# A change to a kernel

A Trainium2 kernel in raw Bass. Each change is traced through the code before it is run; then its result is given, and at the end why.

## The inputs

From the reference program:

~~~python
D_MODEL = 1024
BATCH = 1
SEQ = 512
DEPTH = 1
PLE_DIM = 256
EPS = 1e-6
GLA_HEADS = 4
GLA_DK = D_MODEL // 2 // GLA_HEADS
GLA_DV = D_MODEL // GLA_HEADS
GLA_RANK = 16
GLA_TAU = 16.0
GLA_CHUNK = 64
GLA_QK_W = GLA_HEADS * GLA_DK
GLA_V_W = GLA_HEADS * GLA_DV
ATT_GROUPS = ((128, 1), (512, 4), (2048, 16))
ATT_HEADS_PER_GROUP = 4
ATT_HEAD_DIM = 128
N_ATT_GROUPS = len(ATT_GROUPS)
N_ATT_HEADS = N_ATT_GROUPS * ATT_HEADS_PER_GROUP
ATT_W = ATT_HEADS_PER_GROUP * ATT_HEAD_DIM
ATT_BLOCK = 128
REL_BUCKETS = 32
REL_MAX_DIST = 2048
D_FF = 4 * D_MODEL
NEG_INF = -1e30
SPLIT_SIZES = (GLA_QK_W, GLA_QK_W, GLA_V_W, GLA_V_W, GLA_RANK,
               N_ATT_GROUPS * 3 * ATT_W, 2 * D_MODEL)
IN_COLS = sum(SPLIT_SIZES)
DEPTH_2 = 2
CHUNK = 64
A_HEADS = 4
A_WIDTH = D_MODEL
A_HEAD_DIM = A_WIDTH // A_HEADS
CONV_WIDTH = 4
B_HEADS = 8
B_WIDTH = D_MODEL
B_HEAD_DIM = B_WIDTH // B_HEADS
SB_BLOCK = 128
POOL_WINDOWS = (2, 4, 8, 16)
C_GROUPS = len(POOL_WINDOWS)
def setup_inputs(seed=0):
    out = dict(first_inputs(seed))
    for name, value in second_inputs(seed + 1).items():
        if name != "x":
            out[name + "_2"] = value
    return out
def setup_inputs(seed=0):
    import zlib
    import numpy as np
    out = dict(_drawn_inputs(seed))
    spreads = {}
    factors = {'ln1': 2.82,
     'b_a': 2.754,
     'gla_gn': 5.937,
     'ln3': 200.0,
     'post_norm_g_2': 2.889,
     'bias_i_2': 64.0,
     'head_norm_g_2': 4.201,
     'ln2': 7.067,
     'p': 3.075,
     'w_pp': 3.098,
     'w_pg': 4.45}
    for name, (base, spread) in spreads.items():
        noise = np.random.default_rng([zlib.crc32(name.encode()), seed]).standard_normal(out[name].shape)
        drawn = base * np.exp(spread * noise) if base else spread * noise
        out[name] = __import__('jax').numpy.asarray(drawn.astype(out[name].dtype))
    for name, factor in factors.items():
        out[name] = (out[name] * factor).astype(out[name].dtype)
    return out
~~~

## The kernel

This version passes the check below. Parts that the changes do not touch are left out, as marked.

~~~python
from contextlib import ExitStack
import numpy as np
import concourse.bass as bass
from concourse import mybir
F32 = mybir.dt.float32
F32R = mybir.dt.float32r
U32 = mybir.dt.uint32
ACT = mybir.ActivationFunctionType
ALU = mybir.AluOpType
AX = mybir.AxisListType.X
P = 128
SEQ = 512
MT = SEQ // P
D = 1024
KD = D // P
NCOL = 512
RING = 8
# ... lines 18 to 23 left out
REL_BUCKETS, REL_MAX_DIST = 32, 2048
D_FF, PLE = 4 * D, 256
LSTM_HEADS, LSTM_HD, CONV = 4, 256, 4
LO_AT = 32
SB_HEADS = 8
# ... lines 29 to 33 left out
KEYS = (2 * P, P, P)
REPS = P // ATT_HEADS
def bucket_one_hot():
    out = np.zeros((REL_BUCKETS + 1, sum(DIAG)), np.float32)
    half = REL_BUCKETS // 2
    for g, (window, dil) in enumerate(ATT_GROUPS):
        for e in range(DIAG[g]):
            steps = (2 * P - 1 - e) if g == 0 else (P - 1 - e)
            ok = 0 <= steps <= P if g < 2 else steps >= 0 and steps % 4 == 0
            row = REL_BUCKETS
            if ok:
# ... lines 45 to 47 left out
                row = dist if dist < half else min(far, REL_BUCKETS - 1)
            out[row, DIAG_AT[g] + e] = 1.0
    return out
def pool_edges():
    t = np.arange(POOL_PAD) + 1
    return np.stack([w / np.minimum(t, w) for w in POOL_WINDOWS]).astype(np.float32)
class Slab:
# ... lines 55 to 60 stand in the diff
    slabs = []
    def slab(name, w, col, row=0, rows=D, banks=MT):
        slabs.append(Slab(name, [w[row + k * P:row + (k + 1) * P, col:col + NCOL] for k in range(rows // P)], banks))
    def narrow(w, col):
        return [w[b * 512:(b + 1) * 512, col:col + P].rearrange("(k p) c -> p k c", p=P) for b in range(2)]
    w_in, w_ab, w_c = W["w_in"], W["w_in_ab_2"], W["w_in_c_2"]
# ... lines 67 to 122 left out
    for i in range(2):
        slab("even_out1", W["w_out_ab_2"], i * NCOL, row=D)
# ... lines 125 to 128 left out
    def pool_mix(g):
        slab("pool_mix", W["pool_w_2"], 0, row=g * NCOL, rows=NCOL)
    pool_in(0)
# ... lines 132 to 142 stand in the diff
        s.at, s.first, s.bank0, s.used0, s.end = at, first, bank0, used0, bank0 + s.banks
        s.need = []
        for c in range(s.banks):
            b = s.phys(c)
            s.need.append(filled[b])
# ... lines 148 to 154 stand in the diff
    by_name = {}
    for s in slabs:
        by_name.setdefault(s.name, []).append(s)
    blocks = [(s, j) for s in slabs for j in range(s.n)]
    n_blocks = len(blocks)
    ctx = ExitStack()
    with ctx:
        def sb(name, shape, dt=F32):
            return ctx.enter_context(nc.sbuf_tensor(name, shape, dt))
        def sem(name):
            return ctx.enter_context(nc.semaphore(name))
        w_raw = sb("w_raw", [P, RING, NCOL])
        w_hi = sb("w_hi", [P, RING, NCOL], F32R)
        w_lo = sb("w_lo", [P, RING, NCOL], F32R)
# ... lines 169 to 187 left out
        stat = sb("stat", [P, 16])
# ... lines 189 to 203 left out
        proj = ctx.enter_context(nc.psum_tensor("proj", [P, 4, 512], F32))
        work = ctx.enter_context(nc.psum_tensor("work", [P, 4, 512], F32))
# ... lines 206 to 226 left out
        squares = view(12288, 16, NCOL)
# ... lines 228 to 250 left out
        lstm_v, k_wa = view(8192, MT, LSTM_HEADS * (LSTM_HD + 1)), view(12304, MT, D)
        lstm_c = view(16400, 2 * LSTM_HEADS, LSTM_HD + 1)
        lstm_s, lstm_w = view(18456, 4, SEQ), view(20504, 2, SEQ)
        row = {k: view(16400 + i * SEQ, SEQ)[0:LSTM_HEADS, :] for i, k in enumerate(
# ... lines 255 to 263 left out
        sb_v, sb_o = [view(12288, MT, SEQ), view(14336, MT, SEQ)], view(0, MT, D)
        sb_l, sb_at = view(16384, 2, SEQ), view(17408, 2, SEQ)
        sb_gate = view(12288, MT, SEQ)
        y, y_gain = view(8192, MT, D), view(0, MT, D)
        post_row = [view(16384, D), view(17408, D)]
# ... lines 269 to 276 left out
        hi_ready, lo_ready = sem("hi_ready"), sem("lo_ready")
        block_used = sem("block_used")
        proj_full, proj_free = sem("proj_full"), sem("proj_free")
        act_hi_ready, act_ready = sem("act_hi_ready"), sem("act_ready")
        aux_hi_ready, aux_ready = sem("aux_hi_ready"), sem("aux_ready")
        turned = sem("turned")
        vec_step, act_step, pool_step = sem("vec_step"), sem("act_step"), sem("pool_step")
# ... lines 284 to 287 left out
        sums_ready, sums_added, root_ready = sem("sums_ready"), sem("sums_added"), sem("root_ready")
# ... lines 289 to 293 left out
        x_final, x_half = sem("x_final"), sem("x_half")
# ... lines 295 to 319 left out
        lstm_gated, ya_ready = sem("lstm_gated"), sem("ya_ready")
        sb_z_full, sb_abs, sb_l1, sb_t, sb_a = sem("sb_z_full"), sem("sb_abs"), sem("sb_l1"), sem("sb_t"), sem("sb_a")
        sb_at_full, sb_at_ready, sb_o_full, sb_o_copied = sem("sb_at_full"), sem("sb_at_ready"), sem("sb_o_full"), sem("sb_o_copied")
# ... lines 323 to 328 stand in the diff
            for name, n in fills:
                out_[name] = at
                at += n
            return out_
        ACT_AT = counted([("ln1", 8), ("gla", 8), ("mix", 8), ("ln2", 8), ("ln3", 8), ("pre0", 8), ("yb", 8),
                          ("pre1", 8), ("mixa", 8)])
        AUX_AT = counted([("att", 4), ("mlp", 4 * (D_FF // NCOL)), ("p", 2), ("ya", 8), ("pool", 16), ("mixb", 8)])
        TURN_AT = counted([("ln1", 8), ("gla", 8), ("ln2", 8), ("p", 2), ("ln3", 8), ("pre0", 8), ("ya", 8), ("yb", 8),
# ... lines 337 to 346 left out
        def end(name, which=-1):
            return by_name[name][which].end
        def aux(tile):
            hi, lo = (aux0_hi, aux0_lo) if tile < 4 else (aux1_hi, aux1_lo)
            return hi[:, tile % 4, :], lo[:, tile % 4, :]
        def tile_of(pair):
            return {"act": lambda k: (act_hi[:, k, :], act_lo[:, k, :]), "aux0": aux, "aux1": lambda k: aux(k + 4),
# ... lines 354 to 360 stand in the diff
        SB_UNITS = SB_HEADS * MT
        SB_STEPS = SB_UNITS + 2
        def spread(group, n):
            todo = [(s, j) for s in group for j in range(s.n)]
            return [todo[len(todo) * i // n:len(todo) * (i + 1) // n] for i in range(n)]
        beside = spread(slabs[by_name["sb_q"][1].at:by_name["even_out0"][1].at + 1], SB_STEPS + 1)
        heads_beside = spread(by_name["lstm_v"], LSTM_HEADS + 1)
# ... lines 368 to 374 left out
        LOOP_SLABS = slabs[first_up.at:first_up.at + 6]
# ... lines 376 to 380 left out
        def _(sp):
            def load(b, src):
                if b >= RING:
                    sp.wait_ge(lo_ready, b - RING + 1)
                sp.dma_start(w_raw[:, b % RING, :] if len(src.shape) == 2 else
                             w_raw[:, b % RING, :].rearrange("p (k c) -> p k c", c=P), src)\
                  .then_inc(raw_loaded[b % RING], 16)
            def load_x(m):
                sp.dma_start(x[:, m, :], W["x"][0, m * P:(m + 1) * P, :]).then_inc(x_loaded[m], 16)
# ... lines 390 to 412 left out
            for dst, src in loads:
                sp.dma_start(dst, src).then_inc(params_loaded, 16)
            at = 1
            while at < len(slabs):
                s = slabs[at]
                if s is first_up:
                    g0 = 2
                    with sp.Fori(0, LOOP_TURNS) as i:
                        b = s.first
                        for t in range(2):
                            for k in range(KD):
                                sp.wait_ge(lo_ready, i * LOOP_BLOCKS + (b - RING + 1))
                                sp.dma_start(w_raw[:, b % RING, :], W["w_mlp1"][
                                    k * P:(k + 1) * P, bass.ds(i * (2 * NCOL) + (g0 + t) * NCOL, NCOL)])\
                                  .then_inc(raw_loaded[b % RING], 16)
                                b += 1
                            for c in range(2):
                                for k in range(4):
                                    sp.wait_ge(lo_ready, i * LOOP_BLOCKS + (b - RING + 1))
                                    sp.dma_start(w_raw[:, b % RING, :], W["w_mlp2"][
                                        bass.ds(i * (2 * NCOL) + (g0 + t - 1) * NCOL + k * P, P),
                                        c * NCOL:(c + 1) * NCOL]).then_inc(raw_loaded[b % RING], 16)
                                    b += 1
                    at += LOOP_TURNS * len(LOOP_SLABS)
                    continue
# ... lines 438 to 447 stand in the diff
            def step(ins):
                steps[0] += 1
                ins.then_inc(pool_step, 1)
                pool.wait_ge(pool_step, steps[0])
# ... lines 452 to 482 left out
        def _(act):
            steps = [0]
            def step(ins):
                steps[0] += 1
                ins.then_inc(act_step, 1)
                act.wait_ge(act_step, steps[0])
# ... lines 489 to 494 left out
            def prepare(end_):
                while prepared[0] < end_:
                    w_hi_of(prepared[0])
                    prepared[0] += 1
            def ahead(s):
                until = s
                while until.at + 1 < len(slabs) and (until is s or until.n == 0):
                    until = slabs[until.at + 1]
                prepare(s.first + s.n)
                prepare(min(until.first + until.n, s.first + s.n + RING - 2))
            def bank(s, c):
                act.wait_ge(proj_full, s.bank0 + c + 1)
                return proj[:, s.phys(c), :]
            def fill_hi(pair, base, n, turn=None, gain=None, src=None, ready=None, after=0, k0=0, beside=None):
                if after:
                    act.wait_ge(proj_full, after)
                sem_, tile = (act_hi_ready, tile_of(pair)) if pair == "act" else (aux_hi_ready, tile_of(pair))
                for k in range(k0, n):
                    hi, _ = tile(k)
                    if turn is not None:
                        act.wait_ge(turned, turn + k + 1)
                        if gain is None:
                            act.copy(hi, work[:, k % 4, :]).then_inc(sem_, 1)
                        else:
                            act.activation(hi, work[:, k % 4, :], ACT.Copy, scale=cols[:, gain + k:gain + k + 1])\
                               .then_inc(sem_, 1)
                    else:
                        act.wait_ge(ready[0], ready[1](k))
                        act.copy(hi, src[:, k, :]).then_inc(sem_, 1)
                    if beside and k >= 3:
                        prepare(beside.first + beside.n + k - 2)
# ... lines 526 to 534 left out
            def sum_squares(src, m, half, what=0, scratch=None):
                col = (what * 2 + half) * MT + m
                return act.activation(squares[:, col if scratch is None else scratch, :], src[:, m, half * NCOL:(half + 1) * NCOL], ACT.Square,
                                      accum_out=stat[:, col:col + 1])
# ... lines 539 to 550 left out
            def sqrt_table():
                act.preload_act_table_set("sqrt_and_others")
            def mean_part(col, own):
                return act.activation(root[:, own], stat[:, col], ACT.Identity, bias=eps_col[:, 0:1], scale=1.0 / D)
            def root_of_rest(own, col, part):
                return act.activation(root[:, own:own + 1], stat[:, col:col + 1], ACT.Sqrt, bias=root[:, part:part + 1],
                                      scale=1.0 / D)
            def halves_squared(src, slabs_):
                ahead(slabs_[0])
                sqrt_table()
                prepare(slabs_[1].first + slabs_[1].n)
                step(half_squared(src, 0, (proj_free, slabs_[0].bank0)))
                step(mean_part(slice(0, MT), slice(2 * MT, 3 * MT)))
            def own_root(src, s, m):
                act.wait_ge(proj_free, s.bank0 + m + 1)
                step(sum_squares(src, m, 1))
                root_of_rest(m, MT + m, 2 * MT + m).then_inc(root_ready, 1)
            def next_root(m):
                act.wait_ge(x_half, m + 1)
                step(sum_squares(x, m, 0, 1, scratch=m))
                step(mean_part(slice(2 * MT + m, 2 * MT + m + 1), slice(3 * MT + m, 3 * MT + m + 1)))
                act.wait_ge(x_final, MT + m + 1)
                step(sum_squares(x, m, 1, 1, scratch=MT + m))
                root_of_rest(MT + m, 3 * MT + m, 3 * MT + m).then_inc(root2_ready, 1)
# ... lines 575 to 667 left out
            for g in range(3):
# ... lines 669 to 678 left out
                for h in range(ATT_HEADS):
                    act.wait_ge(max_ready, 4 * g + h + 1)
                    for z in range(4):
                        c = (g * 4 + z) * 4 + h
                        p_ = att_p[g][:, h, z * KEYS[g]:(z + 1) * KEYS[g]]
                        ins = act.activation(p_, p_, ACT.Exp, bias=att_negmax[:, c:c + 1],
                                             accum_out=att_sum[:, c:c + 1])
# ... lines 686 to 759 left out
            s0 = LOOP_SLABS[0]
# ... lines 761 to 869 left out
            k0, k1 = by_name["lstm_k"]
# ... lines 871 to 946 left out
            def weights(u):
                act.wait_ge(sb_t, u + 1)
                l_ = sb_l[:, u % 2, 0:(u % MT + 1) * P]
                act.activation(l_, l_, ACT.Exp).then_inc(sb_a, 1)
            def weights_copied(u):
# ... lines 952 to 955 left out
                act.copy(sb_at[:, u % 2, 0:nk], work[:, 2, 0:nk]).then_inc(sb_at_ready, 1)
            def sb_values_copied(half):
                s = by_name["sb_v"][half]
                for m in range(MT):
                    act.activation(sb_v[half][:, m, :], bank(s, m), ACT.Copy, scale=even_r[:, m:m + 1]).then_inc(proj_free, 1)
            def gates(i):
                s = by_name["sb_z"][i]
                act.wait_ge(sb_o_full, SB_UNITS // 2)
                for m in range(MT):
                    if i:
                        act.wait_ge(yb_ready, m + 1)
                    act.activation(sb_gate[:, m, :], bank(s, m), ACT.Silu, scale=even_r[:, m:m + 1]).then_inc(proj_free, 1)
                act.preload_act_table_set("natural_log_exp_and_others")
# ... lines 969 to 979 stand in the diff
                for s, j in beside[i]:
                    if j == s.n - 1 and s is by_name["sb_v"][1]:
                        sb_values_copied(1)
# ... lines 983 to 1003 stand in the diff
            own_root(y, s, 3)
            prepare(z0.first + KD)
            next_root(2)
            next_root(3)
            token_hi("pre1", 2, s)
            token_hi("pre1", 3, s)
            prepare(z0.first + KD)
            act.preload_act_table_set("silu_and_others")
            for i, s in enumerate(by_name["odd_z"]):
                ahead(s)
                for c in range(4):
                    act.activation(odd_z[:, 4 * i + c, :], bank(s, c), ACT.Silu).then_inc(proj_free, 1)
            def pool_hi_of(n):
                act.wait_ge(pool_done, n + 1)
                act.copy(aux(n % 8)[0], pooled[:, n % 4, :]).then_inc(aux_hi_ready, 1)
            for g, s in enumerate(by_name["pool_in"]):
                ahead(s)
                for c in range(4):
                    if g:
                        act.wait_ge(pool_done, 4 * (g - 1) + c + 1)
                    act.copy(pool_raw[:, c, POOL_PAD:PADDED], bank(s, c)).then_inc(proj_free, 1)
                if g + 1 == len(POOL_WINDOWS):
                    fill_hi("act", ACT_AT["mixa"], KD, src=odd_z, after=end("pool_in"),
                            ready=(proj_free, lambda k: by_name["pool_mix"][k // 4].bank0 + k % 4 + 1))
                if g:
                    ahead(by_name["pool_mix"][g - 1])
                out0, mix3 = by_name["odd_out0"][0], by_name["pool_mix"][3]
                if g + 1 == len(POOL_WINDOWS):
                    prepare(out0.first + 4)
                for c in range(4):
                    pool_hi_of(4 * g + c)
                    if g + 1 == len(POOL_WINDOWS):
                        prepare((out0.first + KD, mix3.first + 2, mix3.first + 4, mix3.first + 4)[c])
# ... lines 1037 to 1051 stand in the diff
            def step(ins):
                steps[0] += 1
                ins.then_inc(vec_step, 1)
                vec.wait_ge(vec_step, steps[0])
            def bank(s, c):
                vec.wait_ge(proj_full, s.bank0 + c + 1)
                return proj[:, s.phys(c), :]
            def fill_lo(pair, base, n, turn=False, gain=None, src=None, k0=0):
                hi_sem, sem_ = (act_hi_ready, act_ready) if pair == "act" else (aux_hi_ready, aux_ready)
                for k in range(k0, n):
                    hi, lo = tile_of(pair)(k)
                    vec.wait_ge(hi_sem, base + k + 1)
                    v = work[:, k % 4, :] if turn else src[:, k, :]
                    if gain is None:
                        vec.tensor_tensor(lo, v, hi.bitcast(F32), ALU.subtract).then_inc(sem_, 1)
                    else:
                        vec.scalar_tensor_tensor(lo, v, cols[:, gain + k:gain + k + 1], hi.bitcast(F32),
                                                 ALU.mult, ALU.subtract).then_inc(sem_, 1)
# ... lines 1070 to 1072 left out
            def token_sums(name):
                vec.wait_ge(sums_ready, SUMS_AT[name] + 1)
                vec.tensor_tensor(stat[:, ALL], stat[:, ALL], stat[:, MT:2 * MT], ALU.add).then_inc(sums_added, 1)
            def token_scale(name, which=ALL):
                vec.wait_ge(root_ready, ROOT_AT[name] + which.start + 1)
# ... lines 1078 to 1295 left out
            def mlp_rest(full, n, par, n0):
                for c in range(4):
# ... lines 1298 to 1303 left out
                    hi, lo = aux(4 * par + c)
# ... lines 1305 to 1331 left out
            def embedded(i, m):
                s, n = by_name["ple_gate"][i], i * MT + m
                part = slice(i * NCOL, (i + 1) * NCOL)
# ... lines 1335 to 1340 left out
            def final_gain(i, m):
                part = slice(i * NCOL, (i + 1) * NCOL)
# ... lines 1343 to 1376 left out
            def raw_rows(n):
                s = (by_name["lstm_q"] + by_name["lstm_k"])[n]
                for c in range(4):
                    if n:
                        vec.wait_ge(conv_done, 4 * (n - 1) + c + 1)
                    vec.tensor_tensor(conv_raw[:, c, :], bank(s, c), even_r_row, ALU.mult).then_inc(proj_free, 1)
# ... lines 1383 to 1402 left out
            vec.tensor_scalar(row["i"], if_rows[0:H], lstm_b[:, 0:1], None, ALU.add).then_inc(lstm_if_copied, 1)
            convolve(0, 2)
            vec.wait_ge(lstm_f_moved, 16)
            vec.tensor_scalar(row["f"], row["f"], lstm_b[:, 1:2], None, ALU.add).then_inc(lstm_f_ready, 1)
            convolve(0, 3)
            vec.wait_ge(lstm_f_ready, 1)
            step(vec.tensor_scalar(row["min"], row["f"], 0.0, None, ALU.min))
            vec.wait_ge(lstm_l1, 1)
# ... lines 1411 to 1416 stand in the diff
                                            lstm_m[:, c:c + 1], ALU.max, ALU.max))
# ... lines 1418 to 1424 stand in the diff
                                     ALU.mult, ALU.subtract).then_inc(parts_ready, 1)
            vec.tensor_tensor(chunks("inter"), lstm_m[:, 0:MT].unsqueeze(2).to_broadcast([H, MT, P]), chunks("e"), ALU.subtract)
            vec.tensor_tensor(chunks("wa"), chunks("a"), e_last.to_broadcast([H, MT, P]), ALU.subtract)
            vec.tensor_tensor(row["emt"], row["b"], row["e"], ALU.add)
# ... lines 1429 to 1432 left out
            vec.tensor_tensor(parts["inter"][LO_AT:LO_END, :], row["inter"], parts["inter"][0:H, :].bitcast(F32), ALU.subtract)\
# ... lines 1434 to 1448 left out
            for h in range(H):
                vec.wait_ge(neg_e_full, h + 1)
                vec.tensor_tensor(lstm_w[:, h % 2, :].rearrange("p (m t) -> p m t", m=MT),
                                  work[:, 1, :].rearrange("p (m t) -> p m t", m=MT),
                                  upto_neg[:].unsqueeze(1).to_broadcast([P, MT, P]), ALU.add).then_inc(w_masked, 1)
# ... lines 1454 to 1473 left out
            core = by_name["lstm_core"][0]
# ... lines 1475 to 1534 left out
            def output(u):
                h, blk = u // MT, u % MT
                vec.wait_ge(sb_o_full, u + 1)
                vec.tensor_copy(sb_o[:, blk, h * HD:(h + 1) * HD], work[:, 3, 0:HD]).then_inc(sb_o_copied, 1)
            def gated(i):
                vec.wait_ge(sb_o_copied, SB_UNITS // 2 * (i + 1))
                for m in range(MT):
                    vec.wait_ge(proj_free, by_name["sb_z"][i].bank0 + m + 1)
                    o_ = sb_o[:, m, i * NCOL:(i + 1) * NCOL]
                    vec.tensor_tensor(o_, o_, sb_gate[:, m, :], ALU.mult).then_inc(yb_ready, 1)
            def first_half_out(name, i):
                s = by_name[name][i]
                for m in range(MT):
                    vec.tensor_copy(y[:, m, i * NCOL:(i + 1) * NCOL], bank(s, m)).then_inc(proj_free, 1)
# ... lines 1549 to 1551 left out
            for i in range(SB_STEPS + 1):
# ... lines 1553 to 1556 left out
                for s, j in beside[i]:
# ... lines 1558 to 1561 left out
                    elif s is by_name["sb_k"][1]:
                        keys(1)
                    elif s is by_name["sb_z"][0]:
                        gated(0)
# ... lines 1566 to 1585 stand in the diff
                def into_x(m):
                    step(token_scale(name, tile(m)))
                    for half, done in ((0, x_half), (1, x_final)):
                        h_ = slice(half * NCOL, (half + 1) * NCOL)
                        vec.scalar_tensor_tensor(x[:, m, h_], y_gain[:, m, h_], rstd[:, m:m + 1], x[:, m, h_], ALU.mult, ALU.add)\
                           .then_inc(done, 1)
# ... lines 1592 to 1613 stand in the diff
                    into_x(m)
                for m in (2, 3):
                    next_normed(m)
                for m in (2, 3):
                    token_lo("pre1", m)
            layer_out("post0", "even_out0", "even_out1")
# ... lines 1620 to 1622 left out
            def pool_lo_of(n):
                vec.wait_ge(aux_hi_ready, AUX_AT["pool"] + n + 1)
                hi, lo = aux(n % 8)
                vec.tensor_tensor(lo, pooled[:, n % 4, :], hi.bitcast(F32), ALU.subtract).then_inc(aux_ready, 1)
# ... lines 1627 to 1657 left out
        def _(pe):
            def three(out_, a_hi, a_lo, b_hi, b_lo, first, last):
                pe.matmul(out_, a_hi, b_hi, start=first, stop=False)
                pe.matmul(out_, a_hi, b_lo, start=False, stop=False)
                return pe.matmul(out_, a_lo, b_hi, start=False, stop=last)
            def natural(m):
                return slice(m * P, (m + 1) * P)
            def by_stride(z):
                return slice(z, SEQ, 4)
            def slab_block(s, j, kind, pair, k, tokens, wait_bank):
                slot = (s.first + j) % RING
                hi, lo = tile_of(pair)(k)
                wh, wl = w_hi[:, slot, :], w_lo[:, slot, :]
                for c in range(4):
# ... lines 1672 to 1677 left out
                    if j == s.n - 1:
                        ins.then_inc(proj_full, 1)
                ins if j == s.n - 1 else ins.then_inc(block_used, 1)
            def slab(s, kind, pair="act", ready=None, tokens=natural, k0=0, before=None):
                for j in range(s.n):
                    if before:
                        before(j)
                    pe.wait_ge(lo_ready, s.first + j + 1)
                    if ready:
                        pe.wait_ge(ready[0], ready[1] + k0 + j + 1)
                    def wait_bank(c):
# ... lines 1689 to 1695 stand in the diff
                        if before:
                            before(group[0], j)
                        if group is groups[0]:
                            pe.wait_ge(lo_ready, s.first + j + 1)
# ... lines 1700 to 1711 stand in the diff
                            ins.then_inc(block_used, 1)
            ONE_BY_ONE, TWO_BY_TWO, LAST_TWO = ((0,), (1,), (2,), (3,)), ((0, 1), (2, 3)), ((0,), (1,), (2, 3))
            def features_by_half(s, name, before):
                for half in range(2):
                    t = slice(half * 2 * P, (half + 1) * 2 * P)
                    for j in range(s.n):
                        before(half, j)
                        if half == 0:
                            pe.wait_ge(lo_ready, s.first + j + 1)
                        if j == 0:
                            pe.wait_ge(act_ready, ACT_AT[name] + 4 * (half + 1))
                        slot = (s.first + j) % RING
                        for c in range(4):
                            if half == 0 and j == 0 and s.need[c]:
                                pe.wait_ge(proj_free, s.need[c])
# ... lines 1727 to 1729 left out
                            if half and j == s.n - 1:
                                ins.then_inc(proj_full, 1)
                        if half and j < s.n - 1:
                            ins.then_inc(block_used, 1)
            def turn_tokens(name, m):
                for b in range(2):
                    pe.wait_ge(x_normed, normed_count(name, m, b))
                    if m >= 2:
                        pe.wait_ge(act_ready, ACT_AT[name] + 2 * (m - 2) + b + 1)
# ... lines 1739 to 1742 left out
            def slabs_of(name, kind, pair="act", ready=None, skip=0):
                ss = by_name[name][skip:]
                s0 = ss[0]
# ... lines 1746 to 1755 left out
            def narrow_slab(s, bank_):
                for j in range(s.n):
                    pe.wait_ge(lo_ready, s.first + j + 1)
                    slot = (s.first + j) % RING
# ... lines 1760 to 1765 left out
            def turn_tile(src, k, ready_sem, base):
                if k >= 4:
                    pe.wait_ge(ready_sem, base + k - 3)
                for m in range(MT):
                    ins = pe.transpose(work[:, k % 4, m * P:(m + 1) * P], src[:, m, k * P:(k + 1) * P], ident[:])
                ins.then_inc(turned, 1)
            def ahead_of(tile):
                def before(k):
                    for t in range(0 if k == 0 else k + 2, min(k + 3, KD)):
                        tile(t)
                return before
            def turn(src, ready_sem, base):
                return ahead_of(lambda k: turn_tile(src, k, ready_sem, base))
            def early_tiles(name, at):
                def before(c, j):
# ... lines 1781 to 1783 left out
            def late_tiles(name, at):
                def before(half, j):
# ... lines 1786 to 1788 left out
            def ready_act(name):
                return act_ready, ACT_AT[name]
# ... lines 1791 to 1866 left out
            for g in range(3):
# ... lines 1868 to 1875 left out
                for h in range(ATT_HEADS):
# ... lines 1877 to 1879 left out
                    for z in range(4):
                        q_ = att_q[:, h, natural(z)]
                        if g == 0:
                            k0 = max(z - 1, 0) * P
# ... lines 1884 to 1907 left out
            def probs_turned(u):
                h, g = u // 3, u % 3
                pe.wait_ge(p_scaled, u + 1)
                if g == 0:
                    if h:
                        pe.wait_ge(pt_copied[2], h)
                    for at, (z, kb) in enumerate(pairs):
                        k0 = z * KEYS[0] + (0 if kb < z else P)
# ... lines 1916 to 2004 left out
            k0, k1 = by_name["lstm_k"]
# ... lines 2006 to 2016 left out
            def blocks_beside(todo, kind):
                for s, j in todo:
                    pe.wait_ge(lo_ready, s.first + j + 1)
                    slab_block(s, j, kind, "act", j, natural, lambda c: pe.wait_ge(proj_free, s.need[c]))
# ... lines 2021 to 2023 left out
            for h in range(H):
# ... lines 2025 to 2038 left out
                for pair in range(2):
                    if h or pair:
                        pe.wait_ge(lstm_kt_ready, 2 * h + pair)
                    for mm in range(2):
                        for kk in range(2):
                            at = mm * LSTM_HD + kk * P
                            ins = pe.transpose(work[:, 3, at:at + P], lstm_k[:, 2 * h + kk, natural(2 * pair + mm)], ident[:])
                    ins.then_inc(lstm_kt_full, 1)
                    todo = heads_beside[h + 1]
# ... lines 2048 to 2064 stand in the diff
                        for kk in range(2):
                            ins = pe.matmul(proj[:, h, 0:LSTM_HD + 1], lstm_q[:, 2 * h + kk, natural(m)], lstm_c[:, 2 * h + kk, :],
                                            start=False, stop=(kk == 1), skip_group_check=True)
                        ins.then_inc(proj_full, 1)
# ... lines 2069 to 2082 left out
            pe.wait_ge(aux_ready, AUX_AT["ya"] + KD)
            def scores(u):
                half, h, nk = u // 16, u % 16 // MT, (u % MT + 1) * P
                if u % 16 == 0:
                    pe.wait_ge(proj_free, by_name["sb_k"][half].end)
# ... lines 2088 to 2098 left out
            def values(u):
                half, h, n_ = u // 16, u % 16 // MT, u % MT + 1
                if u % 16 == 0:
                    pe.wait_ge(proj_free, by_name["sb_v"][half].end)
                pe.wait_ge(sb_at_ready, u + 1)
                if u:
                    pe.wait_ge(sb_o_copied, u)
                for kb in range(n_):
                    ins = pe.matmul(work[:, 3, 0:HD], sb_at[:, u % 2, natural(kb)], sb_v[half][:, kb, h * HD:(h + 1) * HD],
                                    start=(kb == 0), stop=(kb == n_ - 1))
                ins.then_inc(sb_o_full, 1)
# ... lines 2110 to 2115 stand in the diff
                               "aux" if s.name == "even_out0" else "act", j, natural,
                               lambda c: pe.wait_ge(proj_free, s.need[c]))
                if 1 <= i <= SB_UNITS:
                    weights_turned(i - 1)
# ... lines 2120 to 2126 stand in the diff
            ins_, mixes = by_name["pool_in"], by_name["pool_mix"]
            def mix_group(g):
                slab(mixes[g], "features", pair=f"aux{g % 2}", ready=(aux_ready, AUX_AT["pool"] + 4 * g))
            slab(ins_[0], "features")
# ... lines 2131 to 2141 stand in the diff
_FLAT = {"w_in": (D, -1), "w_a2": (GLA_RANK, -1), "w_o_gla": (D, D), "w_o_attn": (-1, D), "w_out": (D, D),
         "w_mlp1": (D, D_FF), "w_mlp2": (D_FF, D), "w_pp": (PLE, D), "w_pg": (D, D), "w_in_ab_2": (D, -1),
         "w_out_ab_2": (2 * D, D), "w_in_c_2": (D, 2 * C_WIDTH), "pool_w_2": (C_WIDTH, -1), "w_out_c_2": (C_WIDTH, D),
# ... lines 2145 to 2162 left out
~~~

## The check

Each version is built for the chip and then run in the instruction-level simulator with its race detector on. The run must end, and the outputs must be finite and agree with the reference within bounds. A version can fail by a data race, a semaphore race, a deadlock, NaN or inf, wrong values, a read of memory that it has not written, or a refusal by the build. The simulator fills memory that was never written with NaN and refuses most reads of bytes that still belong to an earlier tile.

## Change 1, to the kernel above

~~~diff
--- before.py
+++ after.py
@@ -55,6 +55,7 @@
     def __init__(self, name, sources, banks):
         self.name, self.sources, self.banks = name, sources, banks
         self.n = len(sources)
+        self.own_end = False
     def phys(self, c):
         return c % 4
 def plan_slabs(W):
@@ -132,11 +133,12 @@
     for g in range(1, len(POOL_WINDOWS)):
         pool_in(g)
         pool_mix(g - 1)
-    slab("odd_out0", W["w_out_c_2"], 0)
+    slab("odd_out0", W["w_out_c_2"], 0, banks=0)
     pool_mix(len(POOL_WINDOWS) - 1)
-    slab("odd_out0", W["w_out_c_2"], NCOL)
-    for i in range(2):
-        slab("odd_out1", W["w_out_c_2"], i * NCOL, row=D)
+    slab("odd_out0", W["w_out_c_2"], NCOL, banks=0)
+    slab("odd_out1", W["w_out_c_2"], 0, row=D, banks=0)
+    slabs[-1].own_end = True
+    slab("odd_out1", W["w_out_c_2"], NCOL, row=D)
     first = bank0 = used0 = 0
     filled = [0] * 4
     for at, s in enumerate(slabs):
@@ -148,7 +150,7 @@
             filled[b] = bank0 + c + 1
         first += s.n
         bank0 += s.banks
-        used0 += max(s.n - 1, 0) if s.banks else s.n
+        used0 += max(s.n - 1, 0) if s.banks or s.own_end else s.n
     return slabs
 def two_blocks(nc, W, out):
     slabs = plan_slabs(W)
@@ -323,6 +325,7 @@
         yb_ready, post_loaded = sem("yb_ready"), sem("post_loaded")
         pre1_loaded = sem("pre1_loaded")
         pool_done = sem("pool_done")
+        out_full, out_squared = sem("out_full"), sem("out_squared")
         stored = sem("stored")
         def counted(fills):
             at, out_ = 0, {}
@@ -354,7 +357,9 @@
                     "aux": aux}[pair]
         def wait_used(eng, block):
             s, j = block
-            if s.banks and j == s.n - 1:
+            if s.own_end and j == s.n - 1:
+                eng.wait_ge(out_full, MT)
+            elif s.banks and j == s.n - 1:
                 eng.wait_ge(proj_full, s.end)
             else:
                 eng.wait_ge(block_used, s.used0 + j + 1)
@@ -438,10 +443,12 @@
                 for j, src in enumerate(s.sources):
                     load(s.first + j, src)
                 at += 1
-            for m in range(MT):
+            for m in range(MT - 1):
                 sp.wait_ge(x_final, 2 * MT + m + 1)
                 sp.dma_start(out[0, m * P:(m + 1) * P, :], x[:, m, :]).then_inc(stored, 16)
-            sp.wait_ge(stored, 16 * MT)
+            sp.wait_ge(x_half, 2 * MT)
+            sp.dma_start(out[0, SEQ - P:SEQ, 0:NCOL], x[:, MT - 1, 0:NCOL]).then_inc(stored, 16)
+            sp.wait_ge(stored, 16 * (MT + 1))
         @block.gpsimd
         def _(pool):
             steps = [0]
@@ -969,11 +976,14 @@
             sb_values_copied(0)
             act.preload_act_table_set("natural_log_exp_and_others")
             for i in range(SB_STEPS + 1):
+                gated_ahead = 1 <= i <= SB_UNITS and any(s.name == "sb_z" and j == s.n - 1 for s, j in beside[i - 1])
+                if gated_ahead:
+                    weights(i - 1)
                 if 2 <= i < SB_STEPS:
                     weights_copied(i - 2)
                 if i < SB_UNITS:
                     log_terms(i)
-                if 1 <= i <= SB_UNITS:
+                if 1 <= i <= SB_UNITS and not gated_ahead:
                     weights(i - 1)
                 for s, j in [x_ for later in beside[i:i + 3] for x_ in later]:
                     prepare(s.first + j + 1)
@@ -983,21 +993,21 @@
                     elif j == s.n - 1 and s.name == "sb_z":
                         gates(by_name["sb_z"].index(s))
             ahead(by_name["even_out0"][1])
+            fill_hi("act", ACT_AT["yb"], 2, turn=TURN_AT["yb"], after=end("sb_z"))
             act.wait_ge(yb_ready, 2 * MT)
             for r in range(2):
                 act.dma_start(post_row[r], bass.AP(W["post_norm_g_2"].tensor, r * D, [[0, P], [1, D]]))\
                    .then_inc(post_loaded, 16)
             act.dma_start(pre1_row, bass.AP(W["pre_norm_g_2"].tensor, D, [[0, P], [1, D]])).then_inc(pre1_loaded, 16)
-            fill_hi("act", ACT_AT["yb"], KD, turn=TURN_AT["yb"], after=end("sb_z"), beside=by_name["even_out1"][0])
+            fill_hi("act", ACT_AT["yb"], KD, turn=TURN_AT["yb"], k0=2, beside=by_name["even_out1"][0])
             halves_squared(y, by_name["even_out1"])
             s, z0 = by_name["even_out1"][1], by_name["odd_z"][0]
             own_root(y, s, 0)
             next_root(0)
+            own_root(y, s, 1)
             token_hi("pre1", 0, s)
-            own_root(y, s, 1)
+            next_root(1)
             prepare(z0.first + 2)
-            next_root(1)
-            prepare(z0.first + 5)
             token_hi("pre1", 1, s)
             prepare(z0.first + 7)
             own_root(y, s, 2)
@@ -1037,15 +1047,26 @@
                     elif c == 1:
                         prepare(by_name["pool_in"][g + 1].first + KD)
             ahead(by_name["odd_out0"][0])
-            for m in range(MT):
-                act.copy(y[:, m, 0:NCOL], bank(by_name["odd_out0"][0], m)).then_inc(proj_free, 1)
             ahead(by_name["pool_mix"][3])
             fill_hi("aux", AUX_AT["mixb"], KD, src=odd_z[:, KD:2 * KD, :], after=end("pool_mix"),
                     ready=(proj_free, lambda k: by_name["pool_mix"][2 + k // 4].bank0 + k % 4 + 1))
             ahead(by_name["odd_out0"][1])
-            halves_squared(y, by_name["odd_out1"])
+            s0, s1 = by_name["odd_out1"]
+            ahead(s0)
+            sqrt_table()
+            prepare(s1.first + s1.n)
             for m in range(MT):
-                own_root(y, by_name["odd_out1"][1], m)
+                act.wait_ge(out_full, m + 1)
+                act.activation(squares[:, m, :], work[:, m, :], ACT.Square, accum_out=stat[:, m:m + 1]).then_inc(out_squared, 1)
+            act.wait_ge(out_squared, MT)
+            step(mean_part(slice(0, MT), slice(2 * MT, 3 * MT)))
+            for m in range(MT):
+                act.activation(squares[:, MT + m, :], bank(s1, m), ACT.Square, accum_out=stat[:, MT + m:MT + m + 1])\
+                   .then_inc(out_squared, 1)
+                act.wait_ge(out_squared, MT + m + 1)
+                root_of_rest(m, MT + m, 2 * MT + m).then_inc(root_ready, 1)
+            act.wait_ge(x_final, 3 * MT)
+            act.dma_start(out[0, SEQ - P:SEQ, NCOL:D], x[:, MT - 1, NCOL:D]).then_inc(stored, 16)
         @block.vector
         def _(vec):
             steps = [0]
@@ -1411,6 +1432,7 @@
             step(vec.tensor_tensor(row["min"], row["min"], row["l1"], ALU.subtract))
             step(vec.tensor_tensor_scan(row["b"], lstm_reset[0:H, :], row["min"], 0.0, ALU.mult, ALU.add))
             step(vec.tensor_tensor(row["a"], row["i"], row["b"], ALU.subtract))
+            raw_rows(1)
             for c in range(MT):
                 t0, t1 = c * P, (c + 1) * P
                 step(vec.tensor_tensor_scan(row["e"][:, t0:t1], row["a"][:, t0:t1], row["a"][:, t0:t1],
@@ -1418,7 +1440,6 @@
                 step(vec.tensor_tensor(lstm_m[:, c + 1:c + 2], row["b"][:, t1 - 1:t1], row["e"][:, t1 - 1:t1], ALU.add))
             def chunks(r):
                 return row[r].rearrange("p (m t) -> p m t", m=MT)
-            raw_rows(1)
             e_last = chunks("e")[:, :, P - 1:P]
             step(vec.tensor_scalar(parts["neg_e"][0:H, :], row["e"], -1.0, None, ALU.mult))
             vec.scalar_tensor_tensor(parts["neg_e"][LO_AT:LO_END, :], row["e"], -1.0, parts["neg_e"][0:H, :].bitcast(F32),
@@ -1566,20 +1587,23 @@
                     elif s is by_name["even_out0"][0]:
                         first_half_out("even_out0", 0)
             gated(1)
+            fill_lo("act", ACT_AT["yb"], 2, turn=True)
             first_half_out("even_out0", 1)
             def layer_out(name, first, second):
                 if name == "post0":
-                    fill_lo("act", ACT_AT["yb"], KD, turn=True)
+                    fill_lo("act", ACT_AT["yb"], KD, turn=True, k0=2)
                 else:
                     pool_mixed(3)
                     fill_lo("aux", AUX_AT["mixb"], KD, src=odd_z[:, KD:2 * KD, :])
-                    first_half_out("odd_out0", 1)
-                vec.wait_ge(proj_free, end(first))
+                if name == "post0":
+                    vec.wait_ge(proj_free, end(first))
                 vec.wait_ge(post_loaded, 32)
                 s0, s1 = by_name[second]
+                def added(s, i, m):
+                    part = slice(i * NCOL, (i + 1) * NCOL)
+                    vec.tensor_tensor(y[:, m, part], y[:, m, part], bank(s, m), ALU.add).then_inc(proj_free, 1)
                 def summed(s, i, m):
                     part = slice(i * NCOL, (i + 1) * NCOL)
-                    vec.tensor_tensor(y[:, m, part], y[:, m, part], bank(s, m), ALU.add).then_inc(proj_free, 1)
                     vec.wait_ge(proj_free, s.bank0 + m + 1)
                     step(vec.tensor_tensor(y_gain[:, m, part], y[:, m, part],
                                            post_row[0 if name == "post0" else 1][:, part], ALU.mult))
@@ -1592,22 +1616,31 @@
                 def next_normed(m):
                     second_scale("pre1", tile(m))
                     normed("pre1", m, x, rstd[:, MT + m:MT + m + 1], pre1_row)
-                for m in range(MT):
-                    summed(s0, 0, m)
                 if name == "post1":
                     for m in range(MT):
-                        summed(s1, 1, m)
+                        vec.wait_ge(out_squared, m + 1)
+                        step(vec.tensor_tensor(y_gain[:, m, 0:NCOL], work[:, m, :], post_row[1][:, 0:NCOL], ALU.mult))
+                    for m in range(MT):
+                        vec.wait_ge(out_squared, MT + m + 1)
+                        step(vec.tensor_tensor(y_gain[:, m, NCOL:D], bank(s1, m), post_row[1][:, NCOL:D], ALU.mult))
                         into_x(m)
                     return
+                for m in range(MT):
+                    added(s0, 0, m)
+                    summed(s0, 0, m)
+                added(s1, 1, 0)
                 summed(s1, 1, 0)
                 into_x(0)
                 vec.wait_ge(pre1_loaded, 16)
                 next_normed(0)
+                added(s1, 1, 1)
                 summed(s1, 1, 1)
+                into_x(1)
                 token_lo("pre1", 0)
-                into_x(1)
                 next_normed(1)
                 token_lo("pre1", 1)
+                for m in (2, 3):
+                    added(s1, 1, m)
                 for m in (2, 3):
                     summed(s1, 1, m)
                 for m in (2, 3):
@@ -1689,7 +1722,7 @@
                         if s.need[c]:
                             pe.wait_ge(proj_free, s.need[c])
                     slab_block(s, j, kind, pair, k0 + j, tokens, wait_bank)
-            def slab_by_banks(s, pair, groups, before=None, tokens_ready=None):
+            def slab_by_banks(s, pair, groups, before=None, tokens_ready=None, more=False):
                 assert [c for group in groups for c in group] == list(range(s.banks))
                 for group in groups:
                     for j in range(s.n):
@@ -1700,12 +1733,13 @@
                         slot = (s.first + j) % RING
                         hi, lo = tile_of(pair)(j)
                         for c in group:
-                            if j == 0 and s.need[c]:
+                            if j == 0 and s.need[c] and not more:
                                 pe.wait_ge(proj_free, s.need[c])
                             if j == 0 and tokens_ready:
                                 pe.wait_ge(act_ready, ACT_AT[tokens_ready] + 2 * (c + 1))
                             t = natural(c)
-                            ins = three(proj[:, c, :], hi[:, t], lo[:, t], w_hi[:, slot, :], w_lo[:, slot, :], j == 0, j == s.n - 1)
+                            ins = three(proj[:, c, :], hi[:, t], lo[:, t], w_hi[:, slot, :], w_lo[:, slot, :],
+                                        j == 0 and not more, j == s.n - 1)
                             if j == s.n - 1:
                                 ins.then_inc(proj_full, 1)
                         if group is groups[-1] and j < s.n - 1:
@@ -2048,17 +2082,15 @@
                     blocks_beside(todo[:2] if pair == 0 else todo[2:], "tokens")
             core = by_name["lstm_core"][0]
             va = lstm_v.rearrange("p m (h c) -> p m h c", h=H)
-            pe.wait_ge(proj_free, end("lstm_v"))
             pe.wait_ge(s_ready, H)
             pe.wait_ge(lstm_kt_ready, 2 * H)
             for m in range(MT):
                 for h in range(H):
-                    if m:
-                        pe.wait_ge(proj_free, core.need[4 * m + h])
+                    pe.wait_ge(proj_free, core.need[4 * m + h])
                     ins = pe.matmul(proj[:, h, 0:LSTM_HD + 1], lstm_s[:, h, natural(m)], va[:, m, h, :], start=True, stop=(m == 0),
                                     skip_group_check=True)
-                    if m == 0:
-                        ins.then_inc(proj_full, 1)
+                if m == 0:
+                    ins.then_inc(proj_full, LSTM_HEADS)
                 for h in range(H):
                     if m:
                         pe.wait_ge(lstm_c_ready, 8 * (m - 1) + 2 * h + 2)
@@ -2110,6 +2142,11 @@
             for i in range(SB_STEPS + 1):
                 if i < SB_UNITS:
                     scores(i)
+                if i == SB_STEPS:
+                    pe.wait_ge(yb_ready, MT)
+                    pe.wait_ge(sb_o_copied, SB_UNITS - 1)
+                    for k in range(2):
+                        turn_tile(sb_o, k, act_ready, ACT_AT["yb"])
                 for s, j in beside[i]:
                     pe.wait_ge(lo_ready, s.first + j + 1)
                     slab_block(s, j, "features" if s.name in ("sb_q", "sb_k") else "tokens",
@@ -2120,7 +2157,8 @@
                 if 2 <= i < SB_STEPS:
                     values(i - 2)
             pe.wait_ge(yb_ready, 2 * MT)
-            slab(by_name["even_out1"][0], "tokens", ready=ready_act("yb"), before=turn(sb_o, act_ready, ACT_AT["yb"]))
+            slab(by_name["even_out1"][0], "tokens", ready=ready_act("yb"),
+                 before=ahead_of(lambda k: turn_tile(sb_o, k, act_ready, ACT_AT["yb"]) if k >= 2 else None))
             slab_by_banks(by_name["even_out1"][1], "act", LAST_TWO, before=early_tiles("pre1", [(2, 2), (2, 6)]))
             features_by_half(by_name["odd_z"][0], "pre1", late_tiles("pre1", [6, 7]))
             slabs_of("odd_z", "features", skip=1)
@@ -2131,11 +2169,29 @@
             for g in range(1, len(POOL_WINDOWS)):
                 slab(ins_[g], "features")
                 mix_group(g - 1)
-            slab(by_name["odd_out0"][0], "tokens", ready=ready_act("mixa"))
+            def out_slab(s, pair, banks, free=None, ready=None, more=False):
+                for j in range(s.n):
+                    pe.wait_ge(lo_ready, s.first + j + 1)
+                    if ready:
+                        pe.wait_ge(ready[0], ready[1] + j + 1)
+                    slot = (s.first + j) % RING
+                    hi, lo = tile_of(pair)(j)
+                    for c in range(MT):
+                        if free and j == 0:
+                            pe.wait_ge(proj_free, free[c])
+                        t = natural(c)
+                        ins = three(banks[:, c, :], hi[:, t], lo[:, t], w_hi[:, slot, :], w_lo[:, slot, :],
+                                    j == 0 and not more, j == s.n - 1 and more)
+                        if more and j == s.n - 1:
+                            ins.then_inc(out_full, 1)
+                    if not (more and j == s.n - 1):
+                        ins.then_inc(block_used, 1)
+            out0, out1 = by_name["odd_out0"], by_name["odd_out1"]
+            out_slab(out0[0], "act", work, ready=ready_act("mixa"))
             mix_group(len(POOL_WINDOWS) - 1)
-            slab(by_name["odd_out0"][1], "tokens")
-            slab(by_name["odd_out1"][0], "tokens", pair="aux", ready=(aux_ready, AUX_AT["mixb"]))
-            slab_by_banks(by_name["odd_out1"][1], "aux", ONE_BY_ONE)
+            out_slab(out0[1], "act", proj, free=out1[1].need)
+            out_slab(out1[0], "aux", work, ready=(aux_ready, AUX_AT["mixb"]), more=True)
+            slab_by_banks(out1[1], "aux", ONE_BY_ONE, more=True)
 _INS = ["x", "p", "ln1", "w_in", "w_a2", "b_a", "gla_gn", "w_o_gla", "w_o_attn", "w_out", "ln2", "w_mlp1", "w_mlp2",
         "ln3", "w_pp", "w_pg", "rel_bias", "ln_f", "pre_norm_g_2", "post_norm_g_2", "w_in_ab_2", "conv_qk_2",
         "bias_i_2", "bias_f_2", "head_norm_g_2", "w_out_ab_2", "w_in_c_2", "pool_w_2", "pool_scale_2", "w_out_c_2"]
~~~

### Trace

1. Hunks in order.
   - `Slab.own_end`; `odd_out0` (both) and `odd_out1[0]` become `banks=0`; `used0` counts n-1 for `own_end`.
   - New semaphores `out_full`, `out_squared`; `wait_used` waits `out_full >= 4` for the last `own_end` block.
   - SP stores three full rows plus a left half; ACT stores the last right half; the total is 16*5.
   - ACT: `weights(i-1)` moves ahead after a gate. Yb tiles 0 and 1 are filled early. The roots and `prepare` calls are reordered.
   - ACT tail: copies of `odd_out0` are dropped, and squares are read straight from `work` and `proj`.
   - VectorE: `raw_rows(1)` moves above the scan loop. `summed` is split into `added` and `summed`. post1 reads PSUM.
   - PE: `more` in `slab_by_banks`, core waits per bank with one increment of 4, early `turn_tile` 0 and 1, and `out_slab` on `work`/`proj`.

2. Block accounting. `out_slab` increments `block_used` 8 times for out0[0], 8 for out0[1] and 7 for out1[0], since its last block is skipped under `more`. `used0` adds 8, 8 and 7, then 7 for out1[1]. Block 7 of out1[0] is covered by `out_full >= 4`, and PE raises that once per bank on its last block. Matmuls complete in program order, so 4 means every weight read is over. The counts match.

3. Bank accounting. With `banks=0` those slabs fill nothing, so pool_mix[3] needs pool_mix[2]'s fills, and out1[1].need holds pool_mix[3]'s. `out_slab(out0[1], "act", proj, free=out1[1].need)` waits on these before its first write. out1[1] then skips the wait under `more`, which is right because no other write to `proj` lies between. ACT's removed `proj_free` increments match the removed banks of `odd_out0[0]`.

4. Is `work` free when out0[0] starts? It waits `act_ready >= mixa+1`. That increment follows VectorE's `token_lo("pre1")` in order, and `act_hi_ready` at mixa follows ACT's last pre1 copy. The mixa, pool and mixb fills take SBUF sources. All four banks are therefore idle.

5. Accumulation. In `work`, out0[0] starts at j=0, stop never comes, and out1[0] continues with start False. mix3 and out0[1] write `proj`, which is other banks, so the bits in `work` survive: the Trainium skill's PSUM page has a `first_mm` matmul clear only its own bank and quadrants. In `proj`, out0[1] starts and out1[1] continues. Columns 0:512 land in `work` and the rest in `proj`; the sources agree.

6. Readers of the tail. ACT waits `out_full >= m+1`, squares bank m and raises `out_squared`. VectorE reads bank m only after `out_squared >= m+1`, while ACT is on m+1. For the second half, ACT waits `proj_full` of bank m and VectorE waits 4+m+1. PE is on later banks only, so no bank is shared at once. `mean_part` waits for 4 squares; `root_of_rest` waits for its own. Each `tensor_tensor` has one PSUM input, `work` or `proj`, with `post_row` in SBUF, which is legal. Squares columns 0..7 span 12288..16384, short of `post_row` at 16384.

7. Could writing `y_gain` at 0..4096 or the squares hit live `odd_z`? Its place is left out. Its last readers are the mixb fills, and out1[0] waits all eight `aux_ready` of mixb before `out_full`. Closed by that chain.

8. Prepares near the end. `ahead(odd_out0[1])` reaches block 5 of out1[0], which needs out0[1] block 5. PE gets there once VectorE's `pool_mixed(3)` frees the banks. `ahead(s0)` needs out1[0] block 5, which needs mixb from VectorE's `fill_lo`; ACT has already written its hi parts. `prepare(s1.first + s1.n)` needs `out_full >= 4`, which depends on nothing ACT does later. No cycle appears.

9. Stores. `x_half` is raised only by `into_x`, 4 in post0 and 4 in post1, so `2 * MT` is the last tile's left half. `x_final >= 12` is the last right half. Five DMAs give 80, and SP waits 80.

10. Early yb tiles. At i=34 PE waits `yb_ready >= 4`, so `gated(0)` has written columns 0:512, and tiles 0 and 1 use columns 0:256. It also waits `sb_o_copied >= 31`. Unit 30's copy follows `sb_at_ready` of unit 30, which ACT issues at i=32, after `log_terms(31)`. The VectorE score reads are in lines left out, but output(30) belongs to trip 33 by the loop's length of 35. Banks 0 and 1 are then done with. Tiles 2 and 3 come after `yb_ready >= 8`, hence after output(31) left bank 3 and the last copy left bank 2.

11. The `act` operand tiles 0 and 1 are overwritten after `proj_full >= end("sb_z")`; the blocks remaining are even_out0, read from "aux". `ahead_of(... if k >= 2 else None)` calls tile 2 at k=0, then 3, 4 and so on; tile 4 waits `act_ready` base+1. VectorE fills lo 0 and 1 before `first_half_out`, and those need only ACT's two copies. ACT's `ahead(even_out0[1])` before that needs PE's `beside[33]`, which comes before the turns. No loop forms.

12. `weights(i-1)` ahead of `weights_copied(i-2)`: can `sb_t(i-1)` depend on that copy? The VectorE lines are left out. log_terms(i-1) was issued the trip before, and output(i-3) needs copy i-3, issued at trip i-1. Nothing printed makes unit i-1's terms wait for copy i-2.

13. Post0 reorder. VectorE: added 0, into_x(0), next_normed(0), added 1, into_x(1), token_lo(0), next_normed(1). ACT: own_root 0, next_root 0, own_root 1, token_hi 0, next_root 1, token_hi 1. into_x(1) needs own_root 1, which precedes token_hi 0. PE's early tiles at j=2 and j=6 need next_normed 0 and 1. `prepare(z0.first + 2)` needs blocks 0 and 1, used before j=2. `prepare(+7)` needs block 6, after token 1's turn. It advances.

14. `raw_rows(1)` crosses only scan steps whose waits are VectorE's own `vec_step`. `conv_done` 1..4 was needed just after them already, and row values stay live past the old place, so `conv_raw` cannot be lying on them.

15. Core. `core.need[0..3]` for m=0 are the last fills of banks 0..3. Does h=0 read `va[:, 0, 0]` before it is drained? Tokens slabs put tile 0 in bank 0, so need[0] means the final lstm_v slab's tile 0 is drained, provided the left-out drain goes in bank order; h=3 then waits for the rest, before m=1. The increment total is 4 plus 12 of 1 (the `for kk` loop sits under `if m`), 16 as before. `then_inc(proj_full, LSTM_HEADS)` adds 4 from a compute instruction. The Trainium skill's key constraints say compute semaphores go by 1. This step could be refused by the build, but no printed check does so, and the order is otherwise sound.

16. Weighing. No certain fault was met. The riskiest new access is PE's accumulation in `work` held across mix3, closed by `ready=ready_act("mixa")` and `out_full`. What remains is the increment of 4 and the left-out VectorE and drain lines. A pass is forecast.

Verdict before the run: it passes the check (chance of passing: 80 in 100).

### Result

The version passed the check. It also gave the right result on a Trainium2 chip.

## Why change 1 passed

A near version failed with a data race:

~~~text
PsumBankConflict: PSUM bank conflict (core 0): Activation READ(work) and the earlier DVE READ(work) both use PSUM bank 4, partitions 0-31, and nothing orders them: the earlier instruction is DVE instruction #1153 and engine Activation is only synchronized with DVE instructions through #1152.
Prior Instruction I-7148 : DVE TensorTensor wait:S[out_full]>=1 out=[dt.float32@arena_set:[[22560, 128], [1, 512]]] in=[dt.float32@work_set:[[2048, 128], [1, 512]], dt.float32@arena_set+17408:[[22560, 128], [1, 512]]] op=AluOpType.mult  update:S[vec_step]++1
[cut]
~~~

From that version to this one:

~~~diff
--- before.py
+++ after.py
@@ -326,5 +326,5 @@
         pre1_loaded = sem("pre1_loaded")
         pool_done = sem("pool_done")
-        out_full = sem("out_full")
+        out_full, out_squared = sem("out_full"), sem("out_squared")
         stored = sem("stored")
         def counted(fills):
@@ -1058,9 +1058,11 @@
             for m in range(MT):
                 act.wait_ge(out_full, m + 1)
-                ins = act.activation(squares[:, m, :], work[:, m, :], ACT.Square, accum_out=stat[:, m:m + 1])
-            step(ins)
+                act.activation(squares[:, m, :], work[:, m, :], ACT.Square, accum_out=stat[:, m:m + 1]).then_inc(out_squared, 1)
+            act.wait_ge(out_squared, MT)
             step(mean_part(slice(0, MT), slice(2 * MT, 3 * MT)))
             for m in range(MT):
-                step(act.activation(squares[:, MT + m, :], bank(s1, m), ACT.Square, accum_out=stat[:, MT + m:MT + m + 1]))
+                act.activation(squares[:, MT + m, :], bank(s1, m), ACT.Square, accum_out=stat[:, MT + m:MT + m + 1])\
+                   .then_inc(out_squared, 1)
+                act.wait_ge(out_squared, MT + m + 1)
                 root_of_rest(m, MT + m, 2 * MT + m).then_inc(root_ready, 1)
             act.wait_ge(x_final, 3 * MT)
@@ -1617,7 +1619,8 @@
                 if name == "post1":
                     for m in range(MT):
-                        vec.wait_ge(out_full, m + 1)
+                        vec.wait_ge(out_squared, m + 1)
                         step(vec.tensor_tensor(y_gain[:, m, 0:NCOL], work[:, m, :], post_row[1][:, 0:NCOL], ALU.mult))
                     for m in range(MT):
+                        vec.wait_ge(out_squared, MT + m + 1)
                         step(vec.tensor_tensor(y_gain[:, m, NCOL:D], bank(s1, m), post_row[1][:, NCOL:D], ALU.mult))
                         into_x(m)
~~~

The easiest place to break is the post1 tail, where ScalarE and VectorE now both read the same PSUM bank straight from `work` and `proj`. They read without writing, yet the Trainium skill's PSUM page says two engines on one bank and quadrant collide, reads against reads included.

The near version shows it. Both engines waited on the same `out_full` count, so nothing ordered ScalarE's `Square` of `work[:, m, :]` against VectorE's multiply into `y_gain`. The message names that VectorE instruction, I-7148, waiting `S[out_full]>=1`, and an Activation read of `work` in bank 4.

Here each `Square` carries `.then_inc(out_squared, 1)`, an increment that fires on completion, and VectorE waits `out_squared, m + 1` before reading bank m. ScalarE is then past that bank. The second half repeats it: `bank(s1, m)` alone let both engines in on the same `proj_full` count, and `vec.wait_ge(out_squared, MT + m + 1)` orders them. The message does not name that pair; a likely second conflict, not run.

The long accumulation in `work` across `mix_group` holds because that group writes `proj`, other banks, so its first matmul leaves the bits of `work` set.

The trace in hindsight. The forecast was right. Step 6 decided it: VectorE "reads bank m only after `out_squared >= m+1`" in the first half, and waits for 4+m+1 in the second. Step 16 ranked another access, the accumulation in `work`, as the riskiest; the near version shows the shared read was the one that had broken.



Steps 7, 10, 12 and 15 rested in part on left-out lines: the place of `odd_z`, the trip of `output(30)`, the `sb_t` chain and the drain order of `lstm_v`. Step 9's "raised only by into_x" rests on them as well. The pass settles the doubt of step 15: the build accepted `ins.then_inc(proj_full, LSTM_HEADS)`, an increment of 4, and the version ran right on the chip.

To carry over. When a change makes two engines read a matmul result directly from PSUM instead of an SBUF copy, check that one engine waits for the other's completed read of each bank; waiting for the same producer count does not order them.
